# A change to a kernel

A Trainium2 kernel in Tile for eight cores. Each change is traced through the code before it is run; then its result is given, and at the end why.

## The inputs

From the reference program:

~~~python
D_MODEL = 1024
BATCH = 1
SEQ = 512
DEPTH = 1
N_ATTN_HEADS = 8
SUB_HEAD_DIM = 64
V_HEAD_DIM = 2 * SUB_HEAD_DIM
ATTN_WIDTH = N_ATTN_HEADS * V_HEAD_DIM
ROPE_THETA = 10000.0
Q_BLOCK = 128
LAMBDA_BASE = 0.8
LAMBDA_AMP = 0.6
LAMBDA_RATE = 0.3
LRU_WIDTH = 1024
LRU_BLOCKS = 8
LRU_BLOCK_DIM = LRU_WIDTH // LRU_BLOCKS
CONV_WIDTH = 4
CONV_PAD_LEFT = (CONV_WIDTH - 1) // 2
CONV_PAD_RIGHT = CONV_WIDTH - 1 - CONV_PAD_LEFT
LRU_C = 8.0
N_DIRECTIONS = 2
N_GATED_BRANCHES = 2
PROJ_WIDTH = 3 * ATTN_WIDTH + 2 * LRU_WIDTH + N_GATED_BRANCHES * D_MODEL
SPLIT_POINTS = (ATTN_WIDTH, 2 * ATTN_WIDTH, 3 * ATTN_WIDTH,
                3 * ATTN_WIDTH + LRU_WIDTH, 3 * ATTN_WIDTH + 2 * LRU_WIDTH)
N_GROUPS = 4
EXPERTS_PER_GROUP = 4
N_EXPERTS = N_GROUPS * EXPERTS_PER_GROUP
TOP_K_IN_GROUP = 2
EXPERT_HIDDEN = 512
TOKEN_BLOCK = 128
RMS_EPS = 1e-6
kernel_name = "hybrid_diffattn_rglru_hmoe_encoder"
~~~

The reference program's inputs, by name, type and shape, before any split over the cores:

~~~text
x: bfloat16 [1, 512, 1024]
norm1_gain: bfloat16 [1, 1024]
w_in: bfloat16 [1, 1024, 7168]
b_gates: bfloat16 [1, 2048]
q_norm_gain: bfloat16 [1, 64]
k_norm_gain: bfloat16 [1, 64]
lambda_q1: bfloat16 [1, 64]
lambda_k1: bfloat16 [1, 64]
lambda_q2: bfloat16 [1, 64]
lambda_k2: bfloat16 [1, 64]
attn_subln_gain: bfloat16 [1, 128]
w_attn_o: bfloat16 [1, 1024, 1024]
conv_w: bfloat16 [1, 4, 1024]
conv_b: bfloat16 [1, 1024]
lru_wa: bfloat16 [1, 2, 8, 128, 128]
lru_ba: bfloat16 [1, 2, 1024]
lru_wi: bfloat16 [1, 2, 8, 128, 128]
lru_bi: bfloat16 [1, 2, 1024]
lru_lambda: bfloat16 [1, 2, 1024]
w_lru_o: bfloat16 [1, 1024, 1024]
w_out: bfloat16 [1, 1024, 1024]
norm2_gain: bfloat16 [1, 1024]
w_group_router: bfloat16 [1, 1024, 4]
b_group_router: bfloat16 [1, 4]
w_expert_router: bfloat16 [1, 1024, 16]
b_expert_router: bfloat16 [1, 16]
w_expert_gate: bfloat16 [1, 16, 1024, 512]
w_expert_up: bfloat16 [1, 16, 1024, 512]
w_expert_down: bfloat16 [1, 16, 512, 1024]
~~~

## The kernel

This version passes the check below. Parts that the changes do not touch are left out, as marked.

~~~python
import math
import numpy as np
import concourse.bass as bass
from concourse.libnrt import PhysicalAddress, get_dma_mask_from_physical, logical_to_physical_core_id
from concourse import mybir
F32 = mybir.dt.float32
F16 = mybir.dt.float16
BF = mybir.dt.bfloat16
I32 = mybir.dt.int32
ACT = mybir.ActivationFunctionType
ALU = mybir.AluOpType
AX = mybir.AxisListType
CORES = ("core_a", "core_b", "hbm")
GROUPS = [list(range(8))]
EPS = 1e-6
S = 512
C = 192
NS = 4 * C
HS = NS // 2
NT = NS // 128
D = 1024
def input_shard_spec():
# ... lines 23 to 33 left out
    }
def _tables():
    pos = np.arange(S, dtype=np.float32)
    inv = (10000.0 ** (-np.arange(0, 64, 2, dtype=np.float32) / 64)).astype(np.float32)
    ang = pos[:, None] * inv[None, :]
    cs = np.stack([np.cos(ang), np.sin(ang)]).astype(np.float32)
    return np.ascontiguousarray(cs.reshape(2, 4, 128, 32).transpose(2, 0, 1, 3))
def kernel(tc, ins, outs):
    nc = tc.nc
    V, A, P, T = nc.vector, nc.scalar, nc.gpsimd, nc.tensor
    out = outs[0]
    from contextlib import ExitStack
    with ExitStack() as st:
        sb = st.enter_context(tc.sbuf_pool(name="sb", bufs=1))
# ... lines 48 to 52 left out
        def ps(dt=F32):
            return pp.tile([128, 512 if dt == F32 else 1024], dt, tag="ps", name="ps")
        pid = nc.sync.partition_id()
        vr1 = fp.tile([8, 128], BF, name="vr1")
        nc.scalar.dma_start(out=vr1[:], in_=ins["norm1_gain"][0].rearrange("(a b) -> a b", b=128))
        x_sb = fp.tile([128, 4, D], BF, tag="A8", name="x_sb")
# ... lines 59 to 62 left out
        wq = fp.tile([128, 8, 8, 128], BF, tag="W", name="wq")
        def load_w(j):
            nc.sync.dma_start(
                out=wq[:, :, j, :],
                in_=w_in[:, bass.ds(pid * 128 + j * 1024, 128)].rearrange("(k p) n -> p k n", p=128),
            )
        id32 = sb.tile([128, 128], F32, name="id32")
        P.memset(id32[:], 0.0)
        P.affine_select(out=id32[:], in_=id32[:], compare_op=ALU.not_equal, fill=1.0, base=0, pattern=[[-1, 128]], channel_multiplier=1)
        idb = sb.tile([128, 128], BF, name="idb")
        P.memset(idb[:], 0.0)
        P.affine_select(out=idb[:], in_=idb[:], compare_op=ALU.not_equal, fill=1.0, base=0, pattern=[[-1, 128]], channel_multiplier=1)
        vr = fp.tile([16, 128], BF, name="vr")
        V.memset(vr[:], 0.0)
        pidg = nc.gpsimd.partition_id()
        lam_in = fp.tile([128, 6, 64], BF, name="lam_in")
# ... lines 79 to 91 left out
        tabs = fp.tile([128, 2, 4, 32], F32, name="tabs")
        nc.sync.dma_start(out=tabs[:], in_=nc.inline_tensor(_tables(), name="ropetab")[:])
        load_w(3)
        lw = fp.tile([128, 2, 2, 128], BF, name="lw")
# ... lines 96 to 102 left out
        br = sb.tile([64, 20], BF, name="br")
        nc.sync.dma_start(out=br[:, 0:4], in_=ins["b_group_router"][0].partition_broadcast(64))
        nc.sync.dma_start(out=br[:, 4:20], in_=ins["b_expert_router"][0].partition_broadcast(64))
        x_own = sb.tile([64, D], BF, name="x_own")
        nc.sync.dma_start(out=x_own[:], in_=ins["x"][0, bass.ds(pid * 64, 64), :])
        n2g = sb.tile([128, 8], BF, name="n2g")
        nc.sync.dma_start(out=n2g[:], in_=ins["norm2_gain"][0].rearrange("(p k) -> p k", k=8))
        wr = sb.tile([128, 8, 20], BF, name="wr")
        nc.sync.dma_start(out=wr[:, :, 0:4], in_=ins["w_group_router"][0].rearrange("(p k) n -> p k n", k=8))
        nc.sync.dma_start(out=wr[:, :, 4:20], in_=ins["w_expert_router"][0].rearrange("(p k) n -> p k n", k=8))
        w_ao = sb.tile([128, 8, D], BF, name="w_ao")
        w_lo = sb.tile([128, 8, D], BF, name="w_lo")
        w_ou = sb.tile([128, 8, 8, 128], BF, name="w_ou")
# ... lines 116 to 119 left out
        wg = sb.tile([128, 8, 8, 128], BF, name="wg")
        wu = sb.tile([128, 8, 8, 128], BF, name="wu")
        half = pid // 4
        def load_e(w_sb, n, h):
            src = ins[n][0].rearrange("(i a) (p k) n -> a p i k n", a=2, k=8)
            nc.sync.dma_start(out=w_sb[:, 2 * h : 2 * h + 2], in_=src[bass.ds(half, 1), :, 2 * h : 2 * h + 2].squeeze(0))
# ... lines 126 to 128 left out
        id16 = sb.tile([128, 128], F16, name="id16")
        V.tensor_copy(id16[:], id32[:])
        ones = sb.tile([128, 128], F32, name="ones")
        V.memset(ones[:], 1.0)
        eps_t = sb.tile([128, 1], F32, name="eps_t")
        V.memset(eps_t[:], EPS)
        tiny = sb.tile([128, 1], F32, name="tiny")
        V.memset(tiny[:], 1e-36)
        def rsqrt(dst, a, scale):
            pr = a.shape[0]
            A.activation(dst, a, ACT.Ln, bias=eps_t[:pr], scale=scale)
            return A.activation(dst, dst, ACT.Exp, scale=-0.5)
        def newton(y, a, scale):
            pr, n = a.shape
            g = wk.tile([128, 4], F32, tag="nwg", name="nwg")[:pr, :n]
            t = wk.tile([128, 4], F32, tag="nwt", name="nwt")[:pr, :n]
            V.tensor_scalar(g, a, -0.5 * scale, -0.5 * EPS, ALU.mult, ALU.add)
            V.tensor_tensor(t, y, y, ALU.mult)
            V.tensor_tensor(t, t, g, ALU.mult)
            V.scalar_tensor_tensor(y, t, 1.5, y, ALU.add, ALU.mult)
        ss = fp.tile([128, 4], F32, name="ss")
        xh = fp.tile([128, 8, S], F16, name="xh")
        xl = fp.tile([128, 8, S], F16, tag="B8", name="xl")
        def sumsq(t):
            junk = wk.tile([128, D], BF, tag="f", bufs=4, name="junk")
            A.activation(junk[:], x_sb[:, t, :], ACT.Square, accum_out=ss[:, t : t + 1])
        with tc.manual_schedule(engines={mybir.EngineType.Activation, mybir.EngineType.DVE, mybir.EngineType.PE}):
            pv = ps(BF)
            T.transpose(pv[:, 0:8], vr1[:], idb[0:8, 0:8])
            vg = fp.tile([128, 8], F32, name="vg")
# ... lines 159 to 169 left out
            rx = fp.tile([128, 4], F32, name="rx")
            rsqrt(rx[:], ss[:], 1.0 / D)
            newton(rx[:], ss[:], 1.0 / D)
        def proj_qk(t):
            p = ps()
            for k in range(8):
                for h, src in enumerate((xh, xl)):
                    T.matmul(p[:, 0:256], lhsT=src[:, k, t * 128 : t * 128 + 128], rhs=wq[:, k, 0:2, :].rearrange("p a b -> p (a b)"), start=(k == 0 and h == 0), stop=(k == 7 and h == 1))
            return p
        def proj_T(j):
            p = ps()
            for k in range(8):
                T.matmul(p[:], lhsT=wq[:, k, j, :], rhs=xh[:, k, :], start=(k == 0), stop=(k == 7))
            return p
        dg = fp.tile([128, 4, 128], F32, tag="dg", name="dg")
        for t in range(4):
            V.tensor_scalar(dg[:, t, :], id32[:], rx[:, t : t + 1], None, ALU.mult)
        ta = fp.tile([128, 4, 2, 2, 32], F32, name="ta")
        tb = fp.tile([128, 4, 2, 2, 32], F32, name="tb")
        gq = fp.tile([128, 2, 2, 32], F32, name="gq")
        P.tensor_scalar(gq[:, 0], lam_in[:, 4, :].rearrange("p (a b) -> p a b", a=2), 0.125, None, ALU.mult)
        P.tensor_copy(gq[:, 1], lam_in[:, 5, :].rearrange("p (a b) -> p a b", a=2))
        gqn = fp.tile([128, 2, 32], F32, name="gqn")
        P.tensor_scalar(gqn[:], gq[:, :, 1, :], -1.0, None, ALU.mult)
        for i in range(2):
            for h in range(2):
                P.tensor_tensor(ta[:, :, i, h, :], tabs[:, 0], gq[:, i, h, :].unsqueeze(1).to_broadcast([128, 4, 32]), ALU.mult)
                g = gq[:, i, 0, :] if h else gqn[:, i, :]
                P.tensor_tensor(tb[:, :, i, h, :], tabs[:, 1], g.unsqueeze(1).to_broadcast([128, 4, 32]), ALU.mult)
        vh = fp.tile([128, 4, 128], F16, name="vh")
        vl = fp.tile([128, 4, 128], F16, name="vl")
        ms = fp.tile([128, 4, 4], F32, name="ms")
        q0 = fp.tile([128, 4, 4, 64], F32, name="q0")
        QS = fp.tile([128, 4, 6, 128], F16, name="QS")
        fr = fp.tile([128, 4, 4], F32, name="fr")
        def norm(t, p):
            A.activation(q0[:, t].rearrange("p a b -> p (a b)"), p[:, 0:256], ACT.Copy, scale=rx[:, t : t + 1])
            sq = wk.tile([128, 4, 64], F32, name="sq")
            A.activation(sq[:].rearrange("p a b -> p (a b)"), p[:, 0:256], ACT.Square, scale=rx[:, t : t + 1])
            V.tensor_reduce(ms[:, t, :], sq[:], AX.X, ALU.add)
            return rsqrt(fr[:, t], ms[:, t, :], 1.0 / 64)
        def rope(t):
# ... lines 212 to 215 left out
            m1 = wk.tile([128, 2, 2, 64], F32, name="m1")
            m2 = wk.tile([128, 2, 2, 64], F32, name="m2")
# ... lines 218 to 221 left out
            V.tensor_tensor(m1[:], m1[:], m2[:], ALU.add)
            A.copy(QS[:, t, 0:2, 0:64], m1[:, 0])
            for c in range(2):
                P.tensor_copy(QS[:, t, 2 + c, :].rearrange("p (a b) -> p a b", a=2), m1[:, 1, c, :].unsqueeze(1).to_broadcast([128, 2, 64]))
# ... lines 226 to 229 left out
        pv2 = ps(BF)
        T.transpose(pv2[:, 0:16], vr[:], idb[0:16, 0:16])
        vc = fp.tile([128, 16], F32, name="vc")
        V.tensor_copy(vc[:], pv2[:, 0:16])
        cd = fp.tile([128, 4, 128], BF, name="cd")
        for j in range(4):
            P.tensor_scalar(cd[:, j, :], idb[:], vc[:, j : j + 1], None, ALU.mult)
        sp = fp.tile([128, 2], F32, name="sp")
        nl = fp.tile([128, 2], F32, name="nl")
        V.tensor_scalar(nl[:], vc[:, 9:11], -1.0, None, ALU.mult)
        al = fp.tile([128, 2], F32, name="al")
        V.tensor_tensor(al[:], nl[:], vc[:, 9:11], ALU.min)
        A.activation(sp[:], al[:], ACT.Exp)
        logs.append(A.activation(sp[:], sp[:], ACT.Ln, bias=1.0))
        pR = ps()
        T.matmul(pR[:], lhsT=ones[:], rhs=dg[:].rearrange("p a b -> p (a b)"), start=True, stop=True)
        with ExitStack() as after:
            for i in logs:
                after.enter_context(tc.issue_after(i.ins))
            pret = tc.keep_in_program_order(A.preload_act_table(ACT.Tanh))
        early = ExitStack()
        early.enter_context(tc.issue_after(pret.ins))
        R = fp.tile([128, S], F32, name="R")
        A.copy(R[:], pR[:])
        rope(0)
        lx = fp.tile([128, S + 3], F16, name="lx")
# ... lines 256 to 260 left out
        sp4 = fp.tile([128, 2], F32, name="sp4")
        V.tensor_scalar(sp4[:], sp[:], 4.0, None, ALU.mult)
        sp4n = fp.tile([128, 2], F32, name="sp4n")
        V.tensor_scalar(sp4n[:], sp[:], -4.0, None, ALU.mult)
        hb = fp.tile([128, 8], F32, name="hb")
        V.tensor_scalar(hb[:, 0:8], vc[:, 5:13], 0.5, None, ALU.mult)
        pgate = [proj_T(5)]
        pvv = ps()
        def project_v(t):
            for k in range(8):
                for h, src in enumerate((xh, xl)):
                    T.matmul(pvv[:, t * 128 : t * 128 + 128], lhsT=src[:, k, t * 128 : t * 128 + 128], rhs=wq[:, k, 2, :], start=(k == 0 and h == 0), stop=(k == 7 and h == 1))
        project_v(0)
        project_v(1)
# ... lines 275 to 277 left out
        xr = fp.tile([128, S], F16, name="xr")
# ... lines 279 to 283 left out
        lp = fp.tile([128, 2, 64], F32, name="lp")
        lamp = lam_in[:, 0:4, :].rearrange("p (a b) d -> p a b d", b=2)
        V.tensor_tensor(lp[:], lamp[:, :, 0, :], lamp[:, :, 1, :], ALU.mult)
        ls = fp.tile([128, 2], F32, name="ls")
        V.tensor_reduce(ls[:], lp[:], AX.X, ALU.add)
        le = fp.tile([128, 2], F32, name="le")
        A.activation(le[:], ls[:], ACT.Exp)
        lam_init = 0.8 - 0.6 * math.exp(-0.3 * 0)
        nlam = fp.tile([128, 1], F32, name="nlam")
        V.scalar_tensor_tensor(nlam[:], le[:, 1:2], -lam_init, le[:, 0:1], ALU.add, ALU.subtract)
        sg = fp.tile([128, 1], F32, name="sg")
        V.tensor_scalar(sg[:], vc[:, 13:14], 1.0 - lam_init, None, ALU.mult)
        LA = fp.tile([128, 4, S], F32, tag="A8", name="LA")
        LZ = fp.tile([128, 2, S], F32, name="LZ")
        ga = fp.tile([128, 8, 2, 64], F32, name="ga")
        def gate(i):
            gt = wk.tile([128, S], F32, tag="f", bufs=4, name="gt")
            V.tensor_tensor(gt[:], pgate[i][:], R[:], ALU.mult)
            ins_ = A.activation(gt[:], gt[:], ACT.Tanh, bias=hb[:, 6 + i : 7 + i], scale=0.5)
            P.tensor_scalar(ga[:, :, i, :], gt[:].rearrange("p (s f) -> p s f", s=8), 0.5, 0.5, ALU.mult, ALU.add)
            return ins_
        def recur(d):
            pa = ps()
            T.matmul(pa[:], lhsT=lw[:, 0, d, :], rhs=xr[:], start=True, stop=True)
            pi = ps()
            T.matmul(pi[:], lhsT=lw[:, 1, d, :], rhs=xr[:], start=True, stop=True)
            tha = wk.tile([128, S], F32, tag="f", bufs=4, name="tha")
            A.activation(tha[:], pa[:], ACT.Tanh, bias=hb[:, d : d + 1], scale=0.5)
            thi = wk.tile([128, S], F32, tag="f", bufs=4, name="thi")
# ... lines 313 to 315 left out
            a2 = wk.tile([128, S], F32, tag="f", bufs=4, name="a2")
# ... lines 317 to 322 left out
        gg = fp.tile([128, S], F32, tag="dg", name="gg")
        V.tensor_tensor(gg[:], pg[:], R[:], ALU.mult)
        g2 = wk.tile([128, S], F32, tag="f", bufs=4, name="g2")
# ... lines 326 to 331 left out
        QT = fp.tile([128, 6, S], F16, name="QT")
        for i in range(6):
            p = ps(F16)
            for t in range(4):
                T.transpose(p[:, t * 128 : t * 128 + 128], QS[:, t, i, :], id16[:])
            (A.copy if i % 2 else V.tensor_copy)(QT[:, i, :], p[:, 0:512])
        project_v(3)
        of = fp.tile([128, 4, 128], F32, name="of")
        V.tensor_tensor(of[:], pvv[:].rearrange("p (t d) -> p t d", t=4), rx[:].unsqueeze(2).to_broadcast([128, 4, 128]), ALU.mult)
        A.copy(vh[:].rearrange("p a b -> p (a b)"), of[:].rearrange("p a b -> p (a b)"))
        P.tensor_tensor(vl[:], of[:], vh[:], ALU.subtract)
        V.scalar_tensor_tensor(gg[:], g2[:], 1.0, gg[:], ALU.add, ALU.mult)
        early.close()
        with tc.issue_after(tg.ins), tc.issue_after(tgate.ins):
            pre = tc.keep_in_program_order(nc.scalar.preload_act_table_set("natural_log_exp_and_others"))
        def scores(qt):
            es = []
            sm = wk.tile([128, 2], F32, tag="sm", bufs=3, name="sm")
            for c in range(2):
# ... lines 351 to 353 left out
                nm = wk.tile([128, 1], F32, tag="nm", bufs=4, name="nm")
                V.tensor_reduce(nm[:], p[:], AX.X, ALU.max, negate=True)
                e = wk.tile([128, S], F16, tag="e", bufs=6, name="e")
                A.activation(e[:], p[:], ACT.Exp, bias=nm[:], accum_out=sm[:, c : c + 1])
                es.append(e)
            return es, sm
        sy = fp.tile([128, 8, 2, 64], F16, name="sy")
        yy = fp.tile([128, S], F16, name="yy")
        mso = fp.tile([128, 4], F32, name="mso")
        ro = fp.tile([128, 4], F32, name="ro")
        poT = None
        PTs, rss = {}, {}
        def flip_e(qt):
# ... lines 367 to 371 left out
            PT = wk.tile([128, 8, 128], F16, tag="PT", bufs=2, name="PT")
            V.tensor_copy(PT[:, 0:4].rearrange("p a b -> p (a b)"), p[:, 0:512])
            A.copy(PT[:, 4:8].rearrange("p a b -> p (a b)"), p[:, 512:1024])
            rs = wk.tile([128, 2], F32, tag="rs", bufs=4, name="rs")
            V.reciprocal(rs[:], sm[:])
            V.tensor_tensor(rs[:, 1:2], rs[:, 1:2], nlam[:], ALU.mult)
            PTs[qt], rss[qt] = PT, rs
        def values(qt):
            PT, rs = PTs[qt], rss[qt]
            po = ps()
            for c in range(2):
                for kb in range(4):
                    for h, v in enumerate((vh, vl)):
                        T.matmul(po[:, c * 128 : c * 128 + 128], lhsT=PT[:, c * 4 + kb, :], rhs=v[:, kb, :], start=(kb == 0 and h == 0), stop=(kb == 3 and h == 1))
            o0 = wk.tile([128, 128], F32, tag="o0", bufs=2, name="o0")
            A.activation(o0[:], po[:, 0:128], ACT.Copy, scale=rs[:, 0:1])
            V.scalar_tensor_tensor(of[:, qt, :], po[:, 128:256], rs[:, 1:2], o0[:], ALU.mult, ALU.add)
            oq = wk.tile([128, 128], F32, tag="oq", bufs=2, name="oq")
            A.activation(oq[:], of[:, qt, :], ACT.Square, accum_out=mso[:, qt : qt + 1])
            rsqrt(ro[:, qt : qt + 1], mso[:, qt : qt + 1], 1.0 / 128)
            V.tensor_scalar(of[:, qt, :], of[:, qt, :], ro[:, qt : qt + 1], None, ALU.mult)
        def a2a(dst, src, **kw):
            with tc.collective(replica_groups=GROUPS, shared_outs=[dst], sems=1) as cc:
                (recv,) = cc.sems
                inc = cc.remote_dma_broadcast_einops(dst, src, remote_sem=recv, **kw)
                cc.wait_inc(recv, inc, acquire=[dst])
        gr = sb.tile([128, 8, 128], F32, name="gr")
        yr_ = sb.tile([128, 8, 64], F16, name="yr_")
        sr = sb.tile([128, 8, 2, 64], F16, name="sr")
        order = ExitStack()
        order.enter_context(tc.issue_after(pre.ins))
        st_ = [scores(0)]
        LB = fp.tile([128, 2, S], F32, tag="B8", name="LB")
        st_.append(scores(1))
        w_or = fp.tile([128, 8, D], BF, tag="W", name="w_or")
# ... lines 407 to 415 left out
        sel = sb.tile([4, 2, 128], F16, name="sel")
# ... lines 417 to 422 left out
        cst = sb.tile([128, 2, 128], F16, name="cst")
        nc.sync.dma_start(out=cst[:], in_=nc.inline_tensor(cols, name="coltab")[:])
        ldup, iidup = cst[0:64, 0, :], cst[0:64, 1, :]
        ihalf = sb.tile([64, 2, 128], F16, name="ihalf")
        V.memset(ihalf[:], 0.0)
        for h in range(2):
            V.tensor_copy(ihalf[:, h, 64 * h : 64 * h + 64], iidup[:, 0:64])
        rows = np.zeros((1, 32), np.float16)
        rows[0] = np.repeat(np.arange(4) * C, 8)
        base16 = sb.tile([1, 32], F16, name="base16")
# ... lines 433 to 435 left out
        keep = sb.tile([128, 32], F32, name="keep")
        nc.sync.dma_start(out=keep[:], in_=nc.inline_tensor(kp.reshape(32), name="keeptab")[:].partition_broadcast(128))
        tk = np.arange(NS, dtype=np.float32).reshape(NT, 128).T.copy()
        tokid = sb.tile([128, NT], F32, name="tokid")
        nc.sync.dma_start(out=tokid[:], in_=nc.inline_tensor(tk, name="toktab")[:])
        ones16 = sb.tile([128, 128], F16, name="ones16")
        V.memset(ones16[:], 1.0)
        for k in range(8):
            P.tensor_copy(w_ou[:, k], w_or[:, k].rearrange("p (d j) -> p j d", j=8))
        def root(d):
            A.activation(LZ[:, d], LZ[:, d], ACT.Ln, bias=tiny[:], scale=1.0)
            A.activation(LZ[:, d], LZ[:, d], ACT.Exp, scale=0.5)
            V.tensor_tensor(LA[:, 2 + d], LA[:, 2 + d], LZ[:, d], ALU.mult)
            h, a_, u_ = LB[:, d], LA[:, d], LA[:, 2 + d]
            if d == 1:
                h, a_, u_ = h[:, ::-1], a_[:, ::-1], u_[:, ::-1]
            V.tensor_tensor_scan(h, a_, u_, 0.0, ALU.mult, ALU.add)
        def send_part(qt):
            p = ps()
            T.transpose(p[:, 0:128], of[:, qt, :], id32[:])
            pv_ = p[:, 0:128].rearrange("p (s f) -> p s f", s=2)
            s_ = slice(2 * qt, 2 * qt + 2)
            A.activation(sy[:, s_, 0, :], pv_, ACT.Copy, scale=sg[:])
            V.scalar_tensor_tensor(sy[:, s_, 1, :], pv_, sg[:], sy[:, s_, 0, :], ALU.mult, ALU.subtract)
        flip_e(0)
        st_.append(scores(2))
# ... lines 462 to 481 left out
        front.close()
        sb = st.enter_context(tc.sbuf_pool(name="bp", bufs=1, reuse_waits="tile"))
        wk = st.enter_context(tc.sbuf_pool(name="wk2", bufs=2, reuse_waits="tile"))
        wd = sb.tile([128, 8, D], BF, name="wd")
        for h in range(2):
            V.tensor_copy(wd[0:1, 4 * h, 0:2], sr[0:1, 0, 1, 0:2])
        src = ins["w_expert_down"][0].rearrange("(i a) h d -> a h i d", a=2)
        for h in range(2):
            nc.sync.dma_start(out=wd[:, 4 * h : 4 * h + 4], in_=src[bass.ds(half, 1), :, 4 * h : 4 * h + 4].squeeze(0))
        zero16 = sb.tile([1, 128], F16, name="zero16")
        V.memset(zero16[:], 0.0)
        iota = sb.tile([128, NS], F16, name="iota")
# ... lines 494 to 497 left out
        selg = sb.tile([4, 4, 128], F16, name="selg")
        nc.sync.dma_start(out=selg[:], in_=nc.inline_tensor(sgt, name="selgtab")[:])
        n2 = sb.tile([128, 8], F32, name="n2")
        V.tensor_copy(n2[:], n2g[:])
        wrf = sb.tile([128, 8, 20], F32, name="wrf")
        V.tensor_tensor(wrf[:], wr[:], n2[:].unsqueeze(2).to_broadcast([128, 8, 20]), ALU.mult)
        brf = sb.tile([64, 20], F32, name="brf")
# ... lines 505 to 510 left out
        mg = sb.tile([128, 8, 64], F32, tag="mg", name="mg")
        mg2 = sb.tile([128, 8, 64], F32, tag="mg2", name="mg2")
        V.tensor_tensor(mg2[:], plo[:].rearrange("p (m f) -> p m f", m=8), gr[:, :, 64:128], ALU.mult)
        mh = sb.tile([128, 2, 8, 64], F16, name="mh")
        px = [ps(), ps()]
        for i in range(2):
            for j in range(4):
                T.matmul(px[i][:, j * 64 : j * 64 + 64], lhsT=x_own[:].rearrange("t (p j) -> t j p", j=8)[:, 4 * i + j, :], rhs=idb[0:64, 0:64], start=(j == 0), stop=False)
        def attn_o(q):
            for m in range(4 * q, 4 * q + 4):
                for r in range(8):
                    for h in range(2):
                        T.matmul(pao[q][:, m % 4 * 64 : m % 4 * 64 + 64], lhsT=w_ao[:, r, m * 128 : m * 128 + 128], rhs=sr[:, r, h, :], start=(r == 0 and h == 0), stop=(r == 7 and h == 1))
            s_ = slice(4 * q, 4 * q + 4)
            V.tensor_tensor(mg[:, s_], pao[q][:, 0:256].rearrange("p (m f) -> p m f", m=4), gr[:, s_, 0:64], ALU.mult)
            V.tensor_tensor(mg[:, s_], mg[:, s_], mg2[:, s_], ALU.add)
            A.copy(mh[:, 0, s_], mg[:, s_])
            V.tensor_tensor(mh[:, 1, s_], mg[:, s_], mh[:, 0, s_], ALU.subtract)
        def w_out(q, i):
            for j in range(4):
                for m in range(4 * q, 4 * q + 4):
                    for h in range(2):
                        T.matmul(px[i][:, j * 64 : j * 64 + 64], lhsT=w_ou[:, m, 4 * i + j, :], rhs=mh[:, h, m, :], start=False, stop=(j == 3 and m == 7 and h == 1))
        order = ExitStack()
        order.enter_context(tc.manual_schedule(engines={mybir.EngineType.Activation, mybir.EngineType.DVE, mybir.EngineType.PE}))
        attn_o(0)
        attn_o(1)
        w_out(0, 0)
        w_out(0, 1)
        x2 = sb.tile([128, 8, 64], F32, name="x2")
        x2q = sb.tile([128, 8, 64], F32, tag="mg2", name="x2q")
        xqs = sb.tile([128, 2, 64], F32, name="xqs")
        for i in range(2):
            w_out(1, i)
            s_ = slice(4 * i, 4 * i + 4)
            pv_ = px[i][:, 0:256].rearrange("p (j f) -> p j f", j=4)
            A.activation(x2q[:, s_], pv_, ACT.Square)
            V.tensor_copy(x2[:, s_], pv_)
            V.tensor_reduce(xqs[:, i], x2q[:, s_].rearrange("p j f -> p f j"), AX.X, ALU.add)
        x2g = sb.tile([128, 8, 64], F32, tag="mg", name="x2g")
        P.tensor_tensor(x2g[:], x2[:], n2[:].unsqueeze(2).to_broadcast([128, 8, 64]), ALU.mult)
# ... lines 552 to 560 left out
        n1 = sb.tile([64, 1], F32, name="n1")
        rsqrt(n1[:], pn1[0:64, 0:1], 1.0 / D)
        nr = sb.tile([128, 64], F32, name="nr")
        rsqrt(nr[:], pn[:, 0:64], 1.0 / D)
        lg = sb.tile([64, 20], F32, name="lg")
        V.scalar_tensor_tensor(lg[:], plg[0:64, 0:20], n1[:], brf[:], ALU.mult, ALU.add)
        gmx = sb.tile([64, 1], F32, name="gmx")
        V.tensor_reduce(gmx[:], lg[:, 0:4], AX.X, ALU.max)
        gm = sb.tile([64, 4], F16, name="gm")
        V.tensor_scalar(gm[:], lg[:, 0:4], gmx[:], None, ALU.is_equal)
        h2 = sb.tile([128, 8, 64], BF, name="h2")
        V.tensor_tensor(h2[:], x2g[:], nr[:].unsqueeze(1).to_broadcast([128, 8, 64]), ALU.mult)
        psum.close()
        pp = st.enter_context(tc.psum_pool(name="pp2", bufs=1, reuse_waits="tile"))
        gp = [pp.tile([128, 512], F32, name=f"gp{i}") for i in range(2)]
        up = [pp.tile([128, 512], F32, name=f"up{i}") for i in range(2)]
        sm4 = [pp.tile([128, 512], F32, name=f"sm{i}") for i in range(4)]
        turn = [0]
        def ps(dt=F32):
            t_ = sm4[turn[0] % 4]
            turn[0] += 1
            return t_ if dt == F32 else t_.bitcast(dt)
        h2s = sb.tile([128, 8, 64], BF, name="h2s")
        gma = sb.tile([64, 8, 4], F16, name="gma")
        with tc.collective(replica_groups=GROUPS, shared_outs=[gma[:], h2s[:]], sems=2) as cc:
            s0, s1 = cc.sems
            i0 = cc.remote_dma_broadcast_einops(gma[:], gm[:], remote_sem=s0, repeat="R P F -> S P R F")
            i1 = cc.remote_dma_broadcast_einops(h2s[:], h2[:], remote_sem=s1, rearrange="R P S F -> S P R F")
            cc.wait_inc(s0, i0, acquire=[gma[:]])
            cc.wait_inc(s1, i1, acquire=[h2s[:]])
        ngm = sb.tile([64, 1], F32, name="ngm")
        V.tensor_scalar(ngm[:], gmx[:], -1.0, None, ALU.mult)
        ge = sb.tile([64, 4], F32, name="ge")
        gs = sb.tile([64, 1], F32, name="gs")
        A.activation(ge[:], lg[:, 0:4], ACT.Exp, bias=ngm[:], accum_out=gs[:])
        es = sb.tile([64, 4, 4], F32, name="es")
        V.tensor_tensor(es[:], lg[:, 4:20].rearrange("p (g e) -> p g e", g=4), gm[:].unsqueeze(2).to_broadcast([64, 4, 4]), ALU.mult)
        el = sb.tile([64, 4], F32, name="el")
        V.tensor_reduce(el[:], es[:].rearrange("p g e -> p e g"), AX.X, ALU.add)
        t1m = sb.tile([64, 1], F32, name="t1m")
        V.tensor_reduce(t1m[:], el[:], AX.X, ALU.max)
        k1 = sb.tile([64, 4], F32, name="k1")
        V.tensor_scalar(k1[:], el[:], t1m[:], None, ALU.is_equal)
        e2 = sb.tile([64, 4], F32, name="e2")
        V.scalar_tensor_tensor(e2[:], k1[:], -1e30, el[:], ALU.mult, ALU.add)
        t2m = sb.tile([64, 1], F32, name="t2m")
        V.tensor_reduce(t2m[:], e2[:], AX.X, ALU.max)
        k2 = sb.tile([64, 4], F32, name="k2")
        V.tensor_scalar(k2[:], e2[:], t2m[:], None, ALU.is_equal)
        dt = sb.tile([64, 1], F32, name="dt")
        V.tensor_tensor(dt[:], t2m[:], t1m[:], ALU.subtract)
        ex = sb.tile([64, 1], F32, name="ex")
        A.activation(ex[:], dt[:], ACT.Exp)
        x2t = sb.tile([64, 128, 8], F16, name="x2t")
        for h in range(2):
            p = ps()
            for j in range(4):
                T.transpose(p[0:64, j * 128 : j * 128 + 128], x2[:, 4 * h + j, :], id32[:])
            A.copy(x2t[:, :, 4 * h : 4 * h + 4], p[0:64, :].rearrange("p (j d) -> p d j", j=4))
        pk = ps()
        pkr = pk[:, 0:96].rearrange("p (a g r) -> p a g r", a=3, g=4)
        gmv = gma[:].rearrange("p r g -> p g r")
        T.matmul(pk[:, 0:32], lhsT=ones16[0:1, :], rhs=base16[0:1, :], start=True, stop=False)
        T.matmul(pk[:, 0:32], lhsT=ldup[:], rhs=gmv, start=False, stop=True)
        T.matmul(pk[:, 32:64], lhsT=ones16[0:64, :], rhs=gmv, start=True, stop=True)
        T.matmul(pk[:, 64:96], lhsT=iidup[:], rhs=gmv, start=True, stop=True)
        incl = sb.tile([128, 4, 8], F32, name="incl")
        sl1 = sb.tile([128, 4, 8], F32, name="sl1")
        mxg = sb.tile([128, 1], F32, name="mxg")
        ov = sb.tile([128, 1], F32, name="ov")
        sl = sb.tile([128, 4], F32, name="sl")
        dsl = sb.tile([128, 4], F32, name="dsl")
        gw = sb.tile([64, 1], F32, name="gw")
        w1 = sb.tile([64, 1], F32, name="w1")
        w2 = sb.tile([64, 1], F32, name="w2")
        c4 = sb.tile([64, 4], F32, name="c4")
        c4h = sb.tile([64, 4], F16, name="c4h")
# ... lines 638 to 654 left out
        Pm = sb.tile([128, 4, NS], F16, name="Pm")
        for h in range(2):
            for t in range(4):
                V.tensor_scalar(Pm[:, t, h * HS : h * HS + HS], iota[:, h * HS : h * HS + HS], sl[:, t : t + 1], None, ALU.is_equal)
        ri = sb.tile([1, 5], I32, name="ri")
        V.tensor_scalar(ri[0:1, 0:4], incl[0:1, :, 7], 1.0, float(C), ALU.max, ALU.min)
        V.tensor_copy(ri[0:1, 4:5], ov[0:1, :])
        c4a = sb.tile([64, 8, 4], F16, name="c4a")
        hs = sb.tile([128, 8, NS], BF, name="hs")
        x2r = sb.tile([64, 8, 128], F16, name="x2r")
        block = ExitStack()
        cc = block.enter_context(tc.collective(replica_groups=GROUPS, shared_outs=[c4a[:], hs[:], x2r[:]], sems=4))
        def send(i, dst, src, **kw):
            inc = cc.remote_dma_broadcast_einops(dst, src, remote_sem=cc.sems[i], **kw)
            cc.wait_inc(cc.sems[i], inc, acquire=[dst])
        send(0, c4a[:], c4h[:], repeat="R P F -> S P R F")
        h2k = sb.tile([128, 4, 128], BF, name="h2k")
        p = ps(BF)
        for t in range(4):
            T.transpose(p[:, t * 128 : t * 128 + 128], h2s[:, 2 * t : 2 * t + 2, :].rearrange("p r f -> p (r f)"), idb[:])
        A.copy(h2k[:].rearrange("p a b -> p (a b)"), p[:, 0:512])
        hso = [sb.tile([128, HS], BF, name=f"hso{h}") for h in range(2)]
        for h in range(2):
            for t in range(4):
                T.matmul(gp[h][:, 0:HS], lhsT=h2k[:, t, :], rhs=Pm[:, t, h * HS : h * HS + HS], start=(t == 0), stop=(t == 3))
            A.copy(hso[h][:], gp[h][:, 0:HS])
            send(1 + h, hs[:, :, h * HS : h * HS + HS], hso[h][:], repeat="R P F -> S P R F")
        send(3, x2r[:], x2t[:].rearrange("p d j -> p (d j)").rearrange("p (s f) -> p s f", s=8), rearrange="R P S F -> S P R F")
        block.close()
        fa = sb.tile([128, 4, 8, 128], BF, name="fa")
        P.memset(fa[:], 0.0)
        dg = sb.tile([128, 4, 128], F16, tag="dg", name="dg")
        for t in range(4):
            P.tensor_scalar(dg[:, t, :], id16[:], sl[:, t : t + 1], None, ALU.mult)
        A.preload_act_table(ACT.Silu)
        p = ps()
        T.matmul(p[:, 0:32], lhsT=iidup[:], rhs=c4a[:].rearrange("p r e -> p (r e)"), start=True, stop=True)
        c4k = sb.tile([128, 4, 4], F16, name="c4k")
        gmk = sb.tile([128, 4, 4], F16, name="gmk")
        for c_, d_ in ((c4k, p[:, 0:32].rearrange("p (t h e) -> p h t e", h=2, e=4)), (gmk, pkr[:, 2].rearrange("p g (t h) -> p h t g", h=2))):
            for h in range(2):
                s_ = slice(64 * h, 64 * h + 64)
                V.tensor_copy(c_[s_], d_[s_, h])
        for d in gp + up:
            V.memset(d[:, 0:HS], 0.0)
        why = "the values are clamped to the bounds when they are written"
        _, wv = nc.values_load_multi_w_load_instructions(ri[0:1, 0:4], engines=[mybir.EngineType.PE], min_val=1, max_val=C, skip_runtime_bounds_check_because=why)
        for g in range(4):
            T.move_shape([T.shape_register(g)], [[(1, wv[g])]])
        regs = [T.shape_register(g) for g in range(4)]
        ovr = nc.values_load(ri[0:1, 4:5], engines=[mybir.EngineType.PE, mybir.EngineType.Activation, mybir.EngineType.DVE], min_val=0, max_val=1, skip_runtime_bounds_check_because=why)
        ovd = nc.values_load(ri[0:1, 4:5], engines=[mybir.EngineType.DVE], min_val=0, max_val=1, skip_runtime_bounds_check_because=why)
        hidf = w_lo[:].rearrange("p a b -> p (a b)")[:, 8 * S : 16 * S].rearrange("p (q s) -> p q s", q=8)
        ytf = w_lo[:].rearrange("p a b -> p (a b)")[:, 0 : 8 * S].rearrange("p (j s) -> p j s", j=8)
        gmb = sb.tile([128, S], BF, tag="gmb", name="gmb")
        gms = sb.tile([4, S], F16, name="gms")
        def dense(q):
            for w, d in ((wg, gp[0]), (wu, up[0])):
                for k in range(8):
                    T.matmul(d[:], lhsT=w[:, q, k, :], rhs=hs[:, k, 0:S], start=(k == 0), stop=(k == 7))
            A.activation(hidf[:, q, :], gp[0][:], ACT.Silu)
            V.tensor_tensor(hidf[:, q, :], up[0][:], hidf[:, q, :], ALU.mult)
        with tc.If(ovr > 0):
            for q in range(6):
                dense(q)
        c4s = sb.tile([4, NS], F16, name="c4s")
        cb = sb.tile([128, 2, NS], BF, name="cb")
        for h in range(2):
            p = ps()
            s_ = slice(h * HS, h * HS + HS)
            for t in range(4):
                T.matmul(p[0:4, 0:HS], lhsT=c4k[:, t, :], rhs=Pm[:, t, s_], start=(t == 0), stop=(t == 3))
            A.copy(c4s[:, s_], p[0:4, 0:HS])
        for h in range(2):
            s_ = slice(h * HS, h * HS + HS)
            for b in range(2):
                p = ps()
                T.matmul(p[:, 0:HS], lhsT=sel[:, b, :], rhs=c4s[:, s_], start=True, stop=True)
                (A.copy if b else V.tensor_copy)(cb[:, b, s_], p[:, 0:HS])
        psl = ps()
        slr = sb.tile([128, S], F16, tag="dg", name="slr")
        PT = sb.tile([128, NT, S], F16, name="PT")
        for t in range(4):
            T.matmul(psl[:, t * 128 : t * 128 + 128], lhsT=ones16[:], rhs=dg[:, t, :], start=True, stop=True)
        hid = sb.tile([128, 2, NS], BF, name="hid")
        for h in range(2):
            s_ = slice(h * HS, h * HS + HS)
            for b in range(2):
                for w, d in ((wg, gp[h]), (wu, up[h])):
                    for i in range(2):
                        g = 2 * h + i
                        o_ = slice(i * C, i * C + C)
                        for k in range(8):
                            T.matmul(d[:, o_].shape_from_register(regs[g]), lhsT=w[:, 2 * g + b, k, :], rhs=hs[:, k, g * C : g * C + C].shape_from_register(regs[g]), start=(k == 0), stop=(k == 7))
                sg_ = wk.tile([128, HS], F32, tag="sg_", bufs=2, name="sg_")
                A.activation(sg_[:], gp[h][:, 0:HS], ACT.Silu)
                uu = wk.tile([128, HS], F32, tag="uu", bufs=2, name="uu")
                V.tensor_tensor(uu[:], sg_[:], cb[:, b, s_], ALU.mult)
                V.tensor_tensor(hid[:, b, s_], up[h][:, 0:HS], uu[:], ALU.mult)
                if h + b == 0:
                    A.copy(slr[:], psl[:])
                    for u in range(NT):
                        P.tensor_scalar(PT[:, u, :], slr[:], tokid[:, u : u + 1], None, ALU.is_equal)
                if 2 * h + b in (1, 2):
                    for d in sm4[2 * (2 * h + b) - 2 : 2 * (2 * h + b)]:
                        V.memset(d[:, 0:HS], 0.0)
        with tc.If(ovr > 0):
            for q in range(6, 8):
                dense(q)
            for t in range(4):
                T.matmul(sm4[0][0:4, :], lhsT=gmk[:, t, :], rhs=Pm[:, t, 0:S], start=(t == 0), stop=(t == 3))
            V.tensor_copy(gms[:], sm4[0][0:4, :])
            for q in range(8):
                if q % 2 == 0:
                    T.matmul(sm4[1][:], lhsT=selg[:, q // 2, :], rhs=gms[:], start=True, stop=True)
                    V.tensor_copy(gmb[:], sm4[1][:])
                V.tensor_tensor(hidf[:, q, :], hidf[:, q, :], cb[:, q % 2, 0:S], ALU.mult)
                V.tensor_tensor(hidf[:, q, :], hidf[:, q, :], gmb[:], ALU.mult)
            for j in range(8):
                for q in range(8):
                    T.matmul(sm4[j % 4][:], lhsT=wd[:, q, j * 128 : j * 128 + 128], rhs=hidf[:, q, :], start=(q == 0), stop=(q == 7))
                V.tensor_copy(ytf[:, j, :], sm4[j % 4][:])
        order.close()
        acc = [up[0], gp[0], sm4[0], sm4[1]]
        yt = [sb.tile([128, 8, C], BF, name=f"yt{g}") for g in range(4)]
        ys = sb.tile([128, NT, 128], BF, name="ys")
        yr = [sb.tile([128, 8, HS], BF, name=f"yr{h}") for h in range(2)]
        order = ExitStack()
        order.enter_context(tc.manual_schedule(engines={mybir.EngineType.PE}))
        n = 0
        block = ExitStack()
        cc = block.enter_context(tc.collective(replica_groups=GROUPS, shared_outs=[yr[0][:], yr[1][:]], sems=4))
        for g in range(4):
            for q in range(4):
                y_ = sm4[n % 4]
                for i in range(2):
                    j = 2 * q + i
                    for b in range(2):
                        T.matmul(y_[:, i * C : i * C + C].shape_from_register(regs[g]), lhsT=wd[:, 2 * g + b, j * 128 : j * 128 + 128], rhs=hid[:, b, g * C : g * C + C].shape_from_register(regs[g]), start=(b == 0), stop=(b == 1))
                (A.copy if n % 2 else V.tensor_copy)(yt[g][:, 2 * q : 2 * q + 2, :].rearrange("p j s -> p (j s)"), y_[:, 0:HS])
                n += 1
            w_ = min(C, S - g * C)
            if w_ > 0:
                with tc.If(ovd > 0):
                    V.tensor_copy(yt[g][:, :, 0:w_], ytf[:, :, g * C : g * C + w_])
            send(g, yr[g // 2][:, :, g % 2 * C : g % 2 * C + C], yt[g][:], rearrange="R P S F -> S P R F")
        block.close()
        def total(u):
            h, v = divmod(u, NT // 2)
            s_ = slice(v * 128, v * 128 + 128)
            pq = (gp[1], sm4[2], up[1], sm4[3])[u % 4][:, 0:128]
            for r in range(8):
                T.matmul(pq, lhsT=yr[h][:, r, s_], rhs=idb[:], start=(r == 0), stop=(r == 7))
            (A.copy if u % 2 else V.tensor_copy)(ys[:, u, :], pq)
        def place(u, t):
            T.matmul(acc[t][:, 0:128], lhsT=PT[:, u, t * 128 : t * 128 + 128], rhs=ys[:, u, :], start=False, stop=(u == NT - 1))
        for t in range(4):
            for h in range(2):
                T.matmul(acc[t][:, 0:128], lhsT=ihalf[:, h, :], rhs=x2r[:, 2 * t + h, :], start=(h == 0), stop=False)
        for u in range(NT - 2):
            total(u)
        for u in range(NT - 3):
            for t in range(4):
                place(u, t)
        for u in range(NT - 2, NT):
            total(u)
        for t in range(4):
            for u in range(NT - 3, NT):
                place(u, t)
        order.close()
        ft = sb.tile([128, 4, 128], BF, tag="gmb", name="ft")
        with tc.collective(replica_groups=GROUPS, shared_outs=[fa[:]], sems=4) as cc:
            for t in range(4):
                (A.copy if t % 2 else V.tensor_copy)(ft[:, t, :], acc[t][:, 0:128])
            for arm in tc.SwitchCoreId([mybir.EngineType.Pool]):
                rank = arm.logical % 8
                cores = [logical_to_physical_core_id(arm.logical - rank + r, arm.node_id_4) for r in range(8)]
                to = PhysicalAddress.from_phys(cores[0])
                masks = [get_dma_mask_from_physical(c, cores[0]) for c in cores]
                for t in range(4):
                    cc.remote_dma(fa[:, t, rank, :], ft[:, t, :], remote_sem=cc.sems[t], pid=to.pnc, routing_id=to.rid, dma_engine_mask=masks[rank])
                if rank == 0:
                    for t in range(4):
                        cc.wait_inc(cc.sems[t], sum(m.bit_count() for m in masks), acquire=[fa[:, t]])
        for h in range(2):
            s_ = slice(2 * h, 2 * h + 2)
            nc.sync.dma_start(out=out[0].rearrange("(t p) d -> p t d", p=128)[:, s_], in_=fa[:, s_].rearrange("p t r d -> p t (r d)"))
~~~

## The check

Each version is built for the chip and then run in the instruction-level simulator with its race detector on. The run must end, and the outputs must be finite and agree with the reference within bounds. A version can fail by a data race, a semaphore race, a deadlock, NaN or inf, wrong values, a read of memory that it has not written, or a refusal by the build. The simulator fills memory that was never written with NaN and refuses most reads of bytes that still belong to an earlier tile. Tile gives a tile its slot at its first write; tiles of one tag take their slots in the order in which the code first writes them, while other ready work may be reordered; a deadlock over slots is found when the kernel is built.

## Change 1, to the kernel above

~~~diff
--- before.py
+++ after.py
@@ -725,19 +725,21 @@
             for t in range(4):
                 T.matmul(p[0:4, 0:HS], lhsT=c4k[:, t, :], rhs=Pm[:, t, s_], start=(t == 0), stop=(t == 3))
             A.copy(c4s[:, s_], p[0:4, 0:HS])
+        psl = gp[1]
+        slr = sb.tile([128, S], F16, tag="dg", name="slr")
+        PT = sb.tile([128, NT, S], F16, name="PT")
+        for t in range(4):
+            T.matmul(psl[:, t * 128 : t * 128 + 128], lhsT=ones16[:], rhs=dg[:, t, :], start=True, stop=True)
         for h in range(2):
             s_ = slice(h * HS, h * HS + HS)
             for b in range(2):
                 p = ps()
                 T.matmul(p[:, 0:HS], lhsT=sel[:, b, :], rhs=c4s[:, s_], start=True, stop=True)
                 (A.copy if b else V.tensor_copy)(cb[:, b, s_], p[:, 0:HS])
-        psl = ps()
-        slr = sb.tile([128, S], F16, tag="dg", name="slr")
-        PT = sb.tile([128, NT, S], F16, name="PT")
-        for t in range(4):
-            T.matmul(psl[:, t * 128 : t * 128 + 128], lhsT=ones16[:], rhs=dg[:, t, :], start=True, stop=True)
+        for d in sm4[0:3]:
+            V.memset(d[:, 0:HS], 0.0)
         hid = sb.tile([128, 2, NS], BF, name="hid")
-        for h in range(2):
+        def experts(h):
             s_ = slice(h * HS, h * HS + HS)
             for b in range(2):
                 for w, d in ((wg, gp[h]), (wu, up[h])):
@@ -753,11 +755,35 @@
                 V.tensor_tensor(hid[:, b, s_], up[h][:, 0:HS], uu[:], ALU.mult)
                 if h + b == 0:
                     A.copy(slr[:], psl[:])
+                    V.memset(sm4[3][:, 0:HS], 0.0)
                     for u in range(NT):
                         P.tensor_scalar(PT[:, u, :], slr[:], tokid[:, u : u + 1], None, ALU.is_equal)
-                if 2 * h + b in (1, 2):
-                    for d in sm4[2 * (2 * h + b) - 2 : 2 * (2 * h + b)]:
-                        V.memset(d[:, 0:HS], 0.0)
+        acc = [sm4[t // 2][:, t % 2 * 128 : t % 2 * 128 + 128] for t in range(4)]
+        yt = [sb.tile([128, 8, C], BF, name=f"yt{g}") for g in range(4)]
+        ys = sb.tile([128, NT, 128], BF, name="ys")
+        yr = [sb.tile([128, 8, HS], BF, name=f"yr{h}") for h in range(2)]
+        def down(g, banks):
+            for q in range(4):
+                y_ = banks[q]
+                for i in range(2):
+                    j = 2 * q + i
+                    for b in range(2):
+                        T.matmul(y_[:, i * C : i * C + C].shape_from_register(regs[g]), lhsT=wd[:, 2 * g + b, j * 128 : j * 128 + 128], rhs=hid[:, b, g * C : g * C + C].shape_from_register(regs[g]), start=(b == 0), stop=(b == 1))
+                (A.copy if q % 2 else V.tensor_copy)(yt[g][:, 2 * q : 2 * q + 2, :].rearrange("p j s -> p (j s)"), y_[:, 0:HS])
+            w_ = min(C, S - g * C)
+            if w_ > 0:
+                with tc.If(ovd > 0):
+                    V.tensor_copy(yt[g][:, :, 0:w_], ytf[:, :, g * C : g * C + w_])
+            send(g, yr[g // 2][:, :, g % 2 * C : g % 2 * C + C], yt[g][:], rearrange="R P S F -> S P R F")
+        def total(u):
+            h, v = divmod(u, NT // 2)
+            pq = (gp[0], up[0])[u % 2][:, 0:128]
+            for r in range(8):
+                T.matmul(pq, lhsT=yr[h][:, r, v * 128 : v * 128 + 128], rhs=idb[:], start=(r == 0), stop=(r == 7))
+            (A.copy if u % 2 else V.tensor_copy)(ys[:, u, :], pq)
+        def place(u, t):
+            T.matmul(acc[t], lhsT=PT[:, u, t * 128 : t * 128 + 128], rhs=ys[:, u, :], start=False, stop=(u == NT - 1 and t % 2 == 1))
+        experts(0)
         with tc.If(ovr > 0):
             for q in range(6, 8):
                 dense(q)
@@ -774,68 +800,47 @@
                 for q in range(8):
                     T.matmul(sm4[j % 4][:], lhsT=wd[:, q, j * 128 : j * 128 + 128], rhs=hidf[:, q, :], start=(q == 0), stop=(q == 7))
                 V.tensor_copy(ytf[:, j, :], sm4[j % 4][:])
+        block = ExitStack()
+        cc = block.enter_context(tc.collective(replica_groups=GROUPS, shared_outs=[yr[0][:], yr[1][:]], sems=4))
+        for g in range(2):
+            down(g, sm4)
+        experts(1)
+        for t in range(4):
+            for h in range(2):
+                T.matmul(acc[t], lhsT=ihalf[:, h, :], rhs=x2r[:, 2 * t + h, :], start=(t % 2 == 0 and h == 0), stop=False)
+        total(0)
         order.close()
-        acc = [up[0], gp[0], sm4[0], sm4[1]]
-        yt = [sb.tile([128, 8, C], BF, name=f"yt{g}") for g in range(4)]
-        ys = sb.tile([128, NT, 128], BF, name="ys")
-        yr = [sb.tile([128, 8, HS], BF, name=f"yr{h}") for h in range(2)]
         order = ExitStack()
         order.enter_context(tc.manual_schedule(engines={mybir.EngineType.PE}))
-        n = 0
-        block = ExitStack()
-        cc = block.enter_context(tc.collective(replica_groups=GROUPS, shared_outs=[yr[0][:], yr[1][:]], sems=4))
-        for g in range(4):
-            for q in range(4):
-                y_ = sm4[n % 4]
-                for i in range(2):
-                    j = 2 * q + i
-                    for b in range(2):
-                        T.matmul(y_[:, i * C : i * C + C].shape_from_register(regs[g]), lhsT=wd[:, 2 * g + b, j * 128 : j * 128 + 128], rhs=hid[:, b, g * C : g * C + C].shape_from_register(regs[g]), start=(b == 0), stop=(b == 1))
-                (A.copy if n % 2 else V.tensor_copy)(yt[g][:, 2 * q : 2 * q + 2, :].rearrange("p j s -> p (j s)"), y_[:, 0:HS])
-                n += 1
-            w_ = min(C, S - g * C)
-            if w_ > 0:
-                with tc.If(ovd > 0):
-                    V.tensor_copy(yt[g][:, :, 0:w_], ytf[:, :, g * C : g * C + w_])
-            send(g, yr[g // 2][:, :, g % 2 * C : g % 2 * C + C], yt[g][:], rearrange="R P S F -> S P R F")
+        for g in range(2, 4):
+            down(g, [sm4[2], sm4[3], gp[1], up[1]])
         block.close()
-        def total(u):
-            h, v = divmod(u, NT // 2)
-            s_ = slice(v * 128, v * 128 + 128)
-            pq = (gp[1], sm4[2], up[1], sm4[3])[u % 4][:, 0:128]
-            for r in range(8):
-                T.matmul(pq, lhsT=yr[h][:, r, s_], rhs=idb[:], start=(r == 0), stop=(r == 7))
-            (A.copy if u % 2 else V.tensor_copy)(ys[:, u, :], pq)
-        def place(u, t):
-            T.matmul(acc[t][:, 0:128], lhsT=PT[:, u, t * 128 : t * 128 + 128], rhs=ys[:, u, :], start=False, stop=(u == NT - 1))
-        for t in range(4):
-            for h in range(2):
-                T.matmul(acc[t][:, 0:128], lhsT=ihalf[:, h, :], rhs=x2r[:, 2 * t + h, :], start=(h == 0), stop=False)
-        for u in range(NT - 2):
+        for u in range(1, 3):
             total(u)
-        for u in range(NT - 3):
+        for u in range(3):
             for t in range(4):
                 place(u, t)
-        for u in range(NT - 2, NT):
+        for u in range(3, NT):
             total(u)
         for t in range(4):
-            for u in range(NT - 3, NT):
+            for u in range(3, NT):
                 place(u, t)
         order.close()
         ft = sb.tile([128, 4, 128], BF, tag="gmb", name="ft")
-        with tc.collective(replica_groups=GROUPS, shared_outs=[fa[:]], sems=4) as cc:
-            for t in range(4):
-                (A.copy if t % 2 else V.tensor_copy)(ft[:, t, :], acc[t][:, 0:128])
+        with tc.collective(replica_groups=GROUPS, shared_outs=[fa[:]], sems=2) as cc:
+            for h in range(2):
+                (A.copy if h else V.tensor_copy)(ft[:, 2 * h : 2 * h + 2, :].rearrange("p t d -> p (t d)"), sm4[h][:, 0:256])
             for arm in tc.SwitchCoreId([mybir.EngineType.Pool]):
                 rank = arm.logical % 8
                 cores = [logical_to_physical_core_id(arm.logical - rank + r, arm.node_id_4) for r in range(8)]
                 to = PhysicalAddress.from_phys(cores[0])
                 masks = [get_dma_mask_from_physical(c, cores[0]) for c in cores]
-                for t in range(4):
-                    cc.remote_dma(fa[:, t, rank, :], ft[:, t, :], remote_sem=cc.sems[t], pid=to.pnc, routing_id=to.rid, dma_engine_mask=masks[rank])
+                for h in range(2):
+                    s_ = slice(2 * h, 2 * h + 2)
+                    cc.remote_dma(fa[:, s_, rank, :], ft[:, s_, :], remote_sem=cc.sems[h], pid=to.pnc, routing_id=to.rid, dma_engine_mask=masks[rank])
                 if rank == 0:
-                    for t in range(4):
-                        cc.wait_inc(cc.sems[t], sum(m.bit_count() for m in masks), acquire=[fa[:, t]])
+                    for h in range(2):
+                        cc.wait_inc(cc.sems[h], sum(m.bit_count() for m in masks), acquire=[fa[:, 2 * h : 2 * h + 2]])
         for h in range(2):
             s_ = slice(2 * h, 2 * h + 2)
             nc.sync.dma_start(out=out[0].rearrange("(t p) d -> p t d", p=128)[:, s_], in_=fa[:, s_].rearrange("p t r d -> p t (r d)"))
~~~

### Trace

1. The diff, in order.
 - `psl` moves from `ps()` to `gp[1]`, and its matmuls come before the `cb` loop. `slr` (tag "dg") and `PT` move with it.
 - `V.memset` of `sm4[0:3]` now follows `cb`, and `sm4[3]` is cleared after the `slr` copy. The old paired memsets go.
 - The expert loop becomes `experts(h)`.
 - `down(g, banks)`, `total`, `place`, `acc`, `yt`, `ys` and `yr` are defined earlier. `acc` packs four 128-column groups into `sm4[0]` and `sm4[1]`.
 - `experts(0)`, the second overflow block, the collective's opening, `down` 0 and 1, `experts(1)`, the `x2r` matmuls and `total(0)` run under the first `order`. Then `down` 2 and 3 use `sm4[2], sm4[3], gp[1], up[1]`.
 - The last collective has two sends and two semaphores instead of four.

2. Does `gp[1]` survive as `psl`? Its previous writers are `hso`'s matmul, and the memset over `gp + up`, columns 0:384. `psl` writes all 512 columns as four groups of 128, each started and stopped. The first `dense` block uses `gp[0]` and `up[0]` only, and `experts(0)` likewise. `A.copy(slr[:], psl[:])` is in `experts(0)` at b=0; the next write of `gp[1]` is in `experts(1)`. Tile tracks that write-after-read.

3. The zeros that `gp[1]` held for unused columns are now lost. Are they needed? In `experts(1)`, with for example 100 tokens in group 2, columns 0:100 are written, and 100:192 keep slot numbers from `psl`. `A.activation(sg_[:], gp[h][:, 0:HS], ACT.Silu)` reads all 384. A slot value in the hundreds gives a finite Silu. `cb` at an unused slot is `sel` times `c4s`, and `c4s` sums `c4k` times `Pm`, whose column is all zero there when no `sl` equals that slot. The product is 0, and `up[1]` still has its memset zeros, so `hid` is 0. The computation of `sl` is left out but unchanged. Finite garbage times zero does no harm.

4. Slot of `slr`: tag "dg" with one buffer. The only printed reader of `dg` is the `psl` matmul loop, now earlier, and the first write of `slr` is the ACT copy that already depends on those matmuls. `PT` is written by Pool from SBUF `slr` and `tokid`, which is legal for Pool. No cycle arises.

5. Are all columns of the `sm4` banks finite before `down(0)` and `down(1)`? `y_[:, 0:HS]` is read whole though the matmuls cover only the registered counts. `sm4[0:3]` is memset after the last `ps()` user, and `sm4[3]` in `experts(0)` at b=0. No `ps()` call follows the `cb` loop, since `psl` no longer takes a turn. The overflow block may overwrite the banks, with `sm4[j % 4][:]` full 512-column results; also finite. `down(1)` finds `down(0)`'s values beyond its counts.

6. The second overflow block now sits between the experts. `dense(6)` and `dense(7)` write `gp[0]` and `up[0]` after `experts(0)` has read both; `experts(1)` uses `gp[1]` and `up[1]`. `hidf` times `cb[:, q % 2, 0:S]` needs `cb` complete, and both halves were filled before. `ytf` is finished here, ahead of `down(0)`, whose `ovd` block copies `ytf[:, :, 0:192]`. For g=1 it copies 192:384, for g=2 `w_` is 128, for g=3 it is -64 and is skipped.

7. `down(0)` and `down(1)` read `hid[:, b, 0:384]`. `experts(0)` writes `hid[:, b, 0:384]` for b=0 and 1. Groups 2 and 3 read 384:768, written by `experts(1)`. Each read has its writer. The banks for `down(2)` are `sm4[2]`, `sm4[3]` (last read in `down(1)`, q=2 and 3), and `gp[1]`, `up[1]` (last read in `experts(1)`); columns 0:384 are written in all four. The stale columns sent in `yt` are finite, and reach `place` only against rows of `PT` that are zero at unused slots.

8. `acc` shares banks now: does a start clear a neighbour? The Trainium skill's PSUM page says `first_mm` clears the bits of the whole 2 KiB bank over the quadrants written. t=0, h=0 starts `sm4[0]` and writes 0:128; t=0, h=1 adds. t=1, h=0 has `start=False` on 128:256, where the bits have just been cleared, so it overwrites; h=1 adds. t=2 and t=3 repeat it on `sm4[1]`. No later matmul starts in these banks: `down` 2 and 3 avoid them, and `total` uses `gp[0]` and `up[0]`. The columns are disjoint, as that idiom requires. `place` runs u=0,1,2 for every t, then u=3,4,5: six each. The stop is at t=1 and t=3 with u=5, the last matmul of each bank.

9. `total` banks: u=0 in `gp[0]`, 1 in `up[0]`, 2 in `gp[0]`, and so on. Each reuse waits for its copy into `ys`. `down(2)` is not using these, and `acc` has left them.

10. `total(0)` reads `yr[0][:, r, 0:128]` before `block.close()`. Has the data arrived? `send(0, yr[0][:, :, 0:192], ...)` includes `cc.wait_inc(cc.sems[i], inc, acquire=[dst])`, and 0:128 lies inside that acquired range. The in-flight writes of other sends go to 192:384 and to `yr[1]`, so the bytes differ. `total(1)` spans 128:256, needing sends 0 and 1, and comes after the close. The Trainium skill does not say how a collective treats a read of an acquired part within its block, so no refusal can be taken from it.

11. Could PE wait for ever at `total(0)`? It needs every core's send 0, which needs `experts(0)`, the overflow block and `down(0)`, all ahead of it on each core's PE, ACT and DVE. `down` 2 and 3 come after, and nothing for send 0 needs them. The `x2r` matmuls need the preceding collective, already closed. No ring of waits appears. The first `order` closes while `block` is open, so the two contexts are not nested; neither is a Python error, and `down` finds `cc` at call time, after its rebinding.

12. Last collective: `ft[:, 2h:2h+2]` as [128, 256] from `sm4[h][:, 0:256]`; a PSUM read by DVE, then by ACT. `fa[:, s_, rank, :]` and `ft[:, s_, :]` are both [128, 2, 128]. Each of two semaphores gets one DMA per core, and the wait is the sum of the mask counts, one DMA for each of eight masks. The acquired `fa[:, 2h:2h+2]` matches the output DMA's `s_`. `ft` takes tag "gmb", whose earlier tile ends in the overflow block.

13. Weighing: no fault is found. The riskiest access is `total(0)`'s read inside the open collective, closed by `acquire=[dst]` in `send`; next is the packed `acc`, closed by `start=(t % 2 == 0 and h == 0)`. What remains is unprinted builder behaviour around the overlapping contexts. The forecast is that this version will pass.

Verdict before the run: it passes the check (chance of passing: 78 in 100).

### Result

The version was refused by the build.

~~~text
AssertionError: expected contiguous dims after the partition dim: ap=[[4096, 128], [1024, 2], [1, 128]]
~~~

## Trying a fix

The assertion wants the free dimensions of an access pattern to be one contiguous run, and prints [4096, 128], [1024, 2], [1, 128]. These are the strides of `fa[:, s_, rank, :]`: `fa` is [128, 4, 8, 128], so a partition row has 4096 elements, one `t` has 8 * 128 = 1024, and the slice takes two `t` of 128 columns. Between them lie the other ranks' columns. The old send named one `t` and moved a single run of 128; the merged `cc.remote_dma` set the refusal off. Step 12 compared only shapes. The source `ft[:, s_, :]` is already a run of 256. A repair has to give each rank a run of 256 in `fa` for each half. Changing the layout of `fa` keeps two sends and two semaphores, and the output DMA then has to restore token order.

~~~diff
--- before.py
+++ after.py
@@ -682,5 +682,5 @@
         send(3, x2r[:], x2t[:].rearrange("p d j -> p (d j)").rearrange("p (s f) -> p s f", s=8), rearrange="R P S F -> S P R F")
         block.close()
-        fa = sb.tile([128, 4, 8, 128], BF, name="fa")
+        fa = sb.tile([128, 2, 8, 256], BF, name="fa")
         P.memset(fa[:], 0.0)
         dg = sb.tile([128, 4, 128], F16, tag="dg", name="dg")
@@ -838,9 +838,9 @@
                 for h in range(2):
                     s_ = slice(2 * h, 2 * h + 2)
-                    cc.remote_dma(fa[:, s_, rank, :], ft[:, s_, :], remote_sem=cc.sems[h], pid=to.pnc, routing_id=to.rid, dma_engine_mask=masks[rank])
+                    cc.remote_dma(fa[:, h, rank, :], ft[:, s_, :].rearrange("p t d -> p (t d)"), remote_sem=cc.sems[h], pid=to.pnc, routing_id=to.rid, dma_engine_mask=masks[rank])
                 if rank == 0:
                     for h in range(2):
-                        cc.wait_inc(cc.sems[h], sum(m.bit_count() for m in masks), acquire=[fa[:, 2 * h : 2 * h + 2]])
-        for h in range(2):
-            s_ = slice(2 * h, 2 * h + 2)
-            nc.sync.dma_start(out=out[0].rearrange("(t p) d -> p t d", p=128)[:, s_], in_=fa[:, s_].rearrange("p t r d -> p t (r d)"))
+                        cc.wait_inc(cc.sems[h], sum(m.bit_count() for m in masks), acquire=[fa[:, h]])
+        for h in range(2):
+            for t in range(2):
+                nc.sync.dma_start(out=out[0].rearrange("(t p) (r d) -> p t r d", p=128, r=8)[:, 2 * h + t], in_=fa[:, h, :, t * 128 : t * 128 + 128])
~~~

Both sides of each remote send become [128, 256] with a free step of 1, so the assertion holds. `fa` keeps its 4096 elements per partition, and each semaphore keeps one DMA per core and the same count. Each output DMA has three dimensions, writes its own 128 rows and reads inside the acquired half. The risk is a fault the refusal hid, above all in `total(0)` inside the open collective or the shared banks of `acc`; both look sound. Chance of passing: 77 in 100.

The patched version passed the check.

The run confirms that `fa` laid out as [128, 2, 8, 256] with flattened `ft` satisfies the build, and that the rest of the change passes the simulator; the patched version was not run on a chip. The patch cures the fault for the check, and both merged sends stay. It gives up the two output DMAs for four. "A repair has to give each rank a run of 256" holds only if two sends are kept.

## Why change 1 failed

The deciding rule comes from the message: the operand of `cc.remote_dma` must be contiguous after the partition dimension, and the build asserts it. Before the change each call wrote to `fa[:, t, rank, :]`, whose pattern is `[[4096, 128], [1, 128]]`. The integer `t` left no second block, so the gap that the layout of `fa` puts behind `rank` never entered an operand.

On a chip. The build refuses this version, so no program exists and nothing reaches a chip.

The trace in hindsight. Step 12 went wrong. It said that `fa[:, s_, rank, :]` and `ft[:, s_, :]` "are both [128, 2, 128]" and closed on equal shapes, without working out strides. The destination has a hole that the source lacks, while the removed call always named a single run. That difference was a reason to question the merged call, although the assertion itself stands nowhere in the printed code. Strided destinations such as `hs[:, :, h * HS : h * HS + HS]` go through `remote_dma_broadcast_einops`, a different call, so they vouch for nothing here.

Step 12's semaphore arithmetic holds, and the patched version keeps it: one transfer per core on each semaphore. Step 13 placed the remaining doubt on the overlapping contexts; those lines stand unchanged in the patched version, which passed. The PSUM packing of step 8 is also unchanged there.

To carry over. When a change merges several `cc.remote_dma` calls into one by widening a slice, write out the [step, count] pairs of source and destination from the tile shapes: an integer index or a partial slice behind the widened dimension leaves a gap after the partition dim, which this call refuses even though the shapes agree.
